# A change to a kernel

A Trainium2 kernel in raw Bass. Each change is traced through the code before it is run; then its result is given, and at the end why.

## The inputs

From the reference program:

~~~python
D_MODEL = 2048
BATCH = 1
SEQ = 256
DEPTH = 1
DEC_BATCH = 8
DEC_SEQ = 4
PAST_LEN = 1024
PAGE_SIZE = 128
HEAD_DIM_A = 128
N_HEADS_A = D_MODEL // 256
C_A = N_HEADS_A * HEAD_DIM_A
IDX_HEADS = 8
IDX_DIM = 64
TOPK_MAX = 256
Q_BLOCK = 32
HEAD_B = 64
N_HEADS_B = D_MODEL // 128
C_B = N_HEADS_B * HEAD_B
D_DECAY = 64
D_AAA = 64
D_GATE = 160
LNX_EPS = 64e-5
D_FF = -(-8 * D_MODEL // (3 * 256)) * 256
ROPE_THETA = 500000.0
ROPE_FRACTION = 4
NORM_EPS = 1e-6
COLS_A = [C_A, C_A, C_A, IDX_HEADS * IDX_DIM, IDX_DIM, IDX_HEADS, D_MODEL, D_MODEL]
COLS_B = [C_B, C_B, C_B, D_DECAY, D_AAA, D_GATE]
N_IN_A = 3 * C_A + IDX_HEADS * IDX_DIM + IDX_DIM + IDX_HEADS + 2 * D_MODEL
N_IN_B = 3 * C_B + D_DECAY + D_AAA + D_GATE
kernel_name = 'hybrid_dsa_rwkv7_decoder_step'
~~~

The reference program's inputs, by name, type and shape:

~~~text
x_prompt: float32 [1, 256, 2048]
x_sample: float32 [8, 4, 2048]
cache_k: float32 [1, 80, 128, 8, 128]
cache_v: float32 [1, 80, 128, 8, 128]
cache_kidx: float32 [1, 80, 128, 64]
state_wkv: float32 [1, 8, 16, 64, 64]
state_shift: float32 [1, 8, 2048]
page_table: int32 [8, 8]
g_mix: float32 [1, 2048]
w_in: float32 [1, 2048, 11112]
mu_b: float32 [1, 3360]
w0: float32 [1, 1024]
w2: float32 [1, 64, 1024]
a0: float32 [1, 1024]
a2: float32 [1, 64, 1024]
g2: float32 [1, 160, 1024]
k_k: float32 [1, 1024]
k_a: float32 [1, 1024]
r_k: float32 [1, 16, 64]
lnx_w: float32 [1, 1024]
lnx_b: float32 [1, 1024]
w_pa: float32 [1, 1024, 2048]
w_pb: float32 [1, 1024, 2048]
w_o: float32 [1, 2048, 2048]
g_ffn: float32 [1, 2048]
w_gate: float32 [1, 2048, 5632]
w_up: float32 [1, 2048, 5632]
w_down: float32 [1, 5632, 2048]
g_final: float32 [2048]
~~~

## The kernel

This version passes the check below. Parts that the changes do not touch are left out, as marked.

~~~python
from contextlib import ExitStack
import numpy as np
import concourse.bass as bass
from concourse import mybir
F32 = mybir.dt.float32
F32R = mybir.dt.float32r
I32 = mybir.dt.int32
ALU = mybir.AluOpType
ACT = mybir.ActivationFunctionType
AX = mybir.AxisListType
P = 128
DM, SEQ, NB, NS, PAST, PAGE = 2048, 256, 8, 4, 1024, 128
NSAMP = NB * NS
NT = SEQ + NSAMP
NX = NT + NB
KT = DM // P
HA, DH = 8, 128
IH, IDIM = 8, 64
HB, DB = 16, 64
CT = HB * DB // P
# ... lines 21 to 24 left out
CH = 32
NCH = SEQ // CH
# ... lines 27 to 29 left out
SCALE = DH ** -0.5
# ... lines 31 to 37 stand in the diff
_at = 0
for _n, _w in (("ident", 128), ("ones", 128), ("blk", 128), ("cosA", NT), ("sinA", NT),
               ("cosI", NT), ("sinI", NT), ("gmask", 64), ("negtri", 512),
               ("negblk", 36), ("spread", 128), ("wmask", 128), ("dmask", 32), ("oneseq", NB + 1), ("pick", NSAMP), ("own", 1),
# ... lines 42 to 52 left out
def constants():
    c = np.zeros((P, NCONST), np.float32)
    def put(name, a):
        at, w = CONST[name]
        c[: a.shape[0], at:at + a.shape[1]] = a
# ... lines 58 to 61 left out
    for name, d, reps in (("A", DH, 1), ("I", IDIM, 2)):
# ... lines 63 to 70 left out
        put("cos" + name, np.tile(cos, (reps, 1)))
        put("sin" + name, np.tile(sin, (reps, 1)))
    s, t = np.arange(CH)[:, None], np.arange(CH)[None, :]
    put("gmask", np.tile(np.concatenate([s < t, s <= t], 1).astype(np.float32), (4, 1)))
    q, k = np.arange(SEQ)[:, None], np.arange(SEQ)[None, :]
    put("negtri", np.where(k > q, NEG, 0.0).reshape(2, P, SEQ).transpose(1, 0, 2).reshape(P, -1))
    b, tt = np.arange(NSAMP) // NS, np.arange(NSAMP) % NS
# ... lines 78 to 84 stand in the diff
    put("dmask", (tt[:, None] == tt[None, :]).astype(np.float32))
    put("oneseq", (b[:, None] == np.arange(NB)[None, :]).astype(np.float32))
    put("pick", np.tile(np.eye(NSAMP), (4, 1)))
    put("own", np.concatenate([np.arange(NSAMP) // (2 * NS) == g for g in range(4)])[:, None])
    first = np.concatenate([np.arange(SEQ) % CH, np.arange(NSAMP) % NS])
    put("keep", np.tile((first != 0).astype(np.float32), (P, 1)))
    same = (s // NS == t // NS)
    put("smask", np.tile(np.concatenate([same & (s < t), same & (s <= t)], 1).astype(np.float32), (4, 1)))
    put("eyeb", np.tile(np.concatenate([np.eye(CH), np.zeros((CH, CH))], 0), (2, 1)))
    put("krow", np.tile(np.repeat([0.0, 1.0], CH), 2)[:, None])
    put("seqm", np.tile((b[:, None] == np.arange(NB)[None, :]).astype(np.float32), (4, 1)))
    return c
def program(nc, wst, wdn, xT, cst_d, prm_d, lora_d, kT_d, v_d, ki_d, wkv_d, pt_d, o_y, o_k, o_v, o_ki, o_wkv,
            o_shift, o_wkvs):
    with ExitStack() as ctx:
# ... lines 100 to 104 left out
        def sem(name):
            if name not in sems:
                sems[name] = ctx.enter_context(nc.semaphore(name))
            return sems[name]
# ... lines 109 to 111 left out
        ar = sb("arena", [P, 35520])
        ptab = sb("ptab", [1, NB * NPG], I32)
        small = sb("small", [P, 1420])
        def c_(name):
            at, w = CONST[name]
            return cst[:, at:at + w]
        def p_(name, j, n=1):
            at, w = PRM[name]
            return prm[:, at + j:at + j + n]
        def area(at, *shape):
            n = int(np.prod(shape))
            v = ar[:, at:at + n]
            if len(shape) == 2:
                v = v.rearrange("p (a b) -> p a b", b=shape[1])
            if len(shape) == 3:
                v = v.rearrange("p (a b c) -> p a b c", b=shape[1], c=shape[2])
            return v
        R, K, VP = area(0, CT, NT), area(2304, CT, NT), area(4608, CT, CH + NT)
        V = VP[:, :, CH:]
        AA, DEC, KK, BV = area(7168, CT, NT), area(9472, CT, NT), area(11776, CT, NT), area(14080, CT, NT)
        ARt, BKt = area(16384, NCH, CT, 64), area(20480, NCH, CT, 64)
        KA, Q, VA = area(24576, HA, NT), area(26880, HA, NT), area(29184, HA, NT)
        KQ = area(24576, 2 * HA, NT)
        QI, KI, WI = area(31488, 4, NT), area(32640, NT), area(32928, NT)
# ... lines 136 to 140 left out
        LORA = area(20480 + 1024 + 2 * NT, 1024)
        SW = area(20480 + 2048 + 2 * NT, NT)
        DIF = area(20480 + 2048 + 3 * NT, NT)
        RK = area(0, 2 * CT, NT)
# ... lines 145 to 150 left out
        SST, GS9 = area(10496, CT, NB, DB), area(14592, CT, 64)
        SBK9, SV9, BR9 = area(21504, CT, 2, 64), area(22528, CT, 2, 64), area(23552, CT, DB)
        UV9, GSI = area(3596, CT, DB), area(4108, CT, CH)
        XS9, DX9, YS9 = area(15104, CT, DB), area(15616, CT, DB), area(16128, CT, CH)
        UM = [area(33216 + 1024 * n, 2, NB, DB) for n in range(2)]
        UPD = [area(at, 2, NB * DB) for at in (9472, 15104, 1540, 27168)]
        SCP = area(0, 2, SEQ)
        SCS = area(512, PAST + NS)
        RL, RL2 = area(2568, 512), area(3080, 2, SEQ)
        KIB = [area(at, 2, PAST) for at in (33216, 24576, 26624)]
# ... lines 161 to 171 left out
        SG = sml(2, NT)
        MP = sml(2, SEQ)
        ps = [ctx.enter_context(nc.psum_tensor(f"ps{i}", [P, 512], F32)) for i in range(8)]
# ... lines 175 to 193 left out
        G2 = area(9472, 2, 1024)
# ... lines 195 to 214 left out
        def over(name, base, at, shape, dt=F32R):
# ... lines 216 to 249 left out
        def _(sp):
            def unit(slot, u):
# ... lines 252 to 256 left out
            def units(a, b, load, shift=0):
                turns = (b - a) // 4
                if turns:
                    with sp.Fori(0, turns) as i:
                        for s in range(4):
                            sp.wait_ge(sem("unit_read"), i * 4 + (a + s - 3))
                            load((a + s) % 4, i * 4 + (a + s - shift))
                for u in range(a + 4 * turns, b):
                    sp.wait_ge(sem("unit_read"), u - 3)
                    load(u % 4, u - shift)
# ... lines 267 to 278 left out
            sp.dma_start(LORA, lora_d[0]).then_inc(sem("lora_in"), 16)
            units(4, 8, unit)
            sp.wait_ge(sem("const_in"), 32)
            def ki_pages(pair):
                for a in range(2):
                    for p in range(NPG):
                        at = (2 * pair + a) * NPG + p
                        page = sp.value_load(ptab[0:1, at:at + 1], min_val=0, max_val=POOL - 1)
# ... lines 287 to 298 stand in the diff
            def first_keys(p0, p1):
# ... lines 300 to 306 left out
            def k_half(pages, half, p0=0, p1=NPG):
                w = slice(half * HA // 2 * P, (half + 1) * HA // 2 * P)
# ... lines 309 to 315 stand in the diff
            first_keys(4, NPG)
            units(U_GA + 2, U_GA + 3, unit)
# ... lines 318 to 364 left out
        def _(pe):
            mm, tr = nc.tensor.matmul, nc.tensor.transpose
            ident, ones, blk = c_("ident"), c_("ones"), c_("blk")
            def arrived(u0, s, i):
                pe.wait_ge(sem(f"w_in{(u0 + s) % 4}"), i * 16 + 16 * ((u0 + s) // 4 + 1))
            def tile(u0, s, i, rhs, n, k0=0, k1=KT):
                u = i * 4 + (u0 + s)
                if k0 == 0:
                    arrived(u0, s, i)
                    pe.wait_ge(sem("bank_free"), u + 1)
                slot, out = (u0 + s) % 4, ps[(u0 + s) % 2][:, 0:n]
                for k in range(k0, k1):
                    ins = mm(out, ring[:, slot, k, :], rhs(k), start=(k == 0), stop=(k == KT - 1))
                if k1 == KT:
                    ins.then_inc(sem("unit_read"), 1)
            def fill(u0, g0, g1):
                while g0 < g1:
                    k0 = g0 % KT
                    k1 = min(KT, k0 + g1 - g0)
                    tile(u0 + g0 // KT, 0, 0, h_tok, NT, k0, k1)
                    g0 += k1 - k0
            def tiles(u0, u1, rhs, n):
                pe.wait_ge(sem("bank_free"), u0 + 2)
                turns = (u1 - u0) // 4
                if turns > 1:
                    with pe.Fori(0, turns) as i:
                        for s in range(4):
                            tile(u0, s, i, rhs, n)
                else:
                    turns = 0
                for u in range(u0 + 4 * turns, u1):
                    tile(u, 0, 0, rhs, n)
            def first_unit(u0, s, i):
                u = i * 4 + (u0 + s)
                pe.wait_ge(sem("first_split"), u + 1)
                pe.wait_ge(sem("bank_free"), u + 1)
# ... lines 401 to 406 left out
                ins.then_inc(sem("unit_read"), 1)
            h_tok = (lambda k: hT[:, k, 0:NT])
# ... lines 409 to 415 left out
                    ins.then_inc(sem("unit_read"), 1)
# ... lines 417 to 426 left out
            pe.sem_inc(sem("bank_free"), 2)
            pe.sem_inc(sem("chunk_done"), 1)
            pe.wait_ge(sem("dve_chain"), 1)
# ... lines 430 to 458 left out
            pe.wait_ge(sem("bank_free"), 3)
# ... lines 460 to 463 left out
            with pe.Fori(0, (U_IDX - U_RKV) // 4) as i:
                for s in range(4):
                    first_unit(U_RKV, s, i)
# ... lines 467 to 476 stand in the diff
            pe.wait_ge(sem("dve_stage"), 1)
            for j in range(CT):
                pe.wait_ge(sem("lora_out"), min(16, 13 + j))
# ... lines 480 to 495 stand in the diff
                if c >= 2:
                    pe.wait_ge(sem("gram_out"), c - 1)
                bk, ark = (BKt[:, c], ARt[:, c]) if c < NCH else (BK9, AR9)
                for h in range(HB):
                    at, j = 64 * (h % 2), h // 2
# ... lines 501 to 511 stand in the diff
                if n >= 4 and n % 2 == 0:
                    pe.wait_ge(sem("pidx_relu"), n - 2)
                at = 64 * (h % 2)
                mm(ps[(2, 3, 4, 7)[n % 4]][:, 0:SEQ], QI[at:at + 64, h // 2, qt * P:(qt + 1) * P], KI[at:at + 64, 0:SEQ],
# ... lines 516 to 531 left out
                ins.then_inc(sem("sidx_sum"), 1)
# ... lines 533 to 540 stand in the diff
                if j == CT - 1:
                    ins.then_inc(sem("sample_pe"), 1)
            def sample_step(n):
                if n == 0:
                    pe.wait_ge(sem("sample_act"), 4)
# ... lines 546 to 551 left out
                    pe.wait_ge(sem("sample_act"), 10)
# ... lines 553 to 557 left out
                    pe.wait_ge(sem("sample_act"), 14)
# ... lines 559 to 566 left out
                    pe.wait_ge(sem("sample_act"), 10 + 2 * n)
# ... lines 568 to 578 left out
                    pe.wait_ge(sem("sample_act"), 22)
# ... lines 580 to 584 left out
                if n >= 7:
                    pe.wait_ge(sem("sample_act"), 31 + 10 * (n - 7))
                    for jj in range(2):
                        for at in (0, 64):
                            ins = mm(ps[5 + jj][at:at + 64, :], BR9[at:at + 64, 2 * (n - 7) + jj, :],
# ... lines 590 to 596 stand in the diff
            for b in range(NB):
                a, pair = b % 2, b // 2
# ... lines 599 to 650 stand in the diff
                    tr(ps[4 + j // 4][:, (j % 4) * P:(j % 4 + 1) * P], SBK[:, j].rearrange("p a n -> p (a n)"), ident)
                for j in range(CT):
# ... lines 653 to 659 stand in the diff
                pe.wait_ge(sem("state"), n + 1)
# ... lines 661 to 667 left out
                for h in range(HB):
                    row, j, out = x_out(h)
# ... lines 670 to 676 stand in the diff
                    row, j = 64 * (h % 2), h // 2
# ... lines 678 to 684 stand in the diff
                    row, j = 64 * (h % 2), h // 2
# ... lines 686 to 691 left out
                for h in range(HB):
                    row, j = 64 * (h % 2), h // 2
# ... lines 694 to 703 stand in the diff
                for h in range(4):
                    tr(ps[2 + 2 * t][:, h * P:(h + 1) * P], VA[:, h, t * P:(t + 1) * P], ident)
            for h in range(HA):
                ins = tr(ps[6 + h // 4][0:NSAMP, (h % 4) * P:(h % 4 + 1) * P], VA[:, h, SEQ:NT], ident)
# ... lines 708 to 713 left out
            def pscore(n):
                qt, h = n // HA, n % HA
# ... lines 716 to 730 left out
            def pvalue(n):
                qt, h = n // HA, n % HA
# ... lines 733 to 739 left out
            def y_turn(n):
                if n == 1:
                    pe.wait_ge(sem("bank_free"), U_GA + 2)
                for q in range(4):
# ... lines 744 to 749 left out
                    if n in (3, 4):
                        j = 4 * (n - 3) + q
                        pe.wait_ge(sem("g2_in"), 32)
                        pe.wait_ge(sem("mean_out"), min(CT, 7 + j))
# ... lines 754 to 760 stand in the diff
                        pe.wait_ge(sem("act_stage"), 4)
# ... lines 762 to 786 left out
            for n in range(2 * HA + 3):
# ... lines 788 to 800 left out
                if n == 2 * HA:
                    pe.wait_ge(sem("mx_done"), NB)
                    pe.wait_ge(sem("ps_out"), 2 * HA)
                    tr(ps[2][0:NB, 0:P], MXC, ident).then_inc(sem("mxT"), 1)
# ... lines 805 to 810 left out
            def weights_turn(b):
# ... lines 812 to 815 left out
                tr(bank[0:NSAMP, 2 * P:2 * P + NSAMP], ER[0:NSAMP, b, 2 * P:], ident[0:NSAMP, 0:NSAMP]).then_inc(
# ... lines 817 to 861 left out
            pe.wait_ge(sem("bank_free"), U_MIX + 2)
# ... lines 863 to 877 left out
                    ins.then_inc(sem("unit_read"), 1)
# ... lines 879 to 885 left out
                    ins.then_inc(sem("unit_read"), 1)
# ... lines 887 to 896 left out
                    ins.then_inc(sem("unit_read"), 1)
# ... lines 898 to 914 left out
                ins.then_inc(sem("unit_read"), 1)
# ... lines 916 to 931 left out
                    ins.then_inc(sem("unit_read"), 1)
# ... lines 933 to 939 left out
        def _(act):
# ... lines 941 to 946 left out
            def first_h_high(g):
                act.wait_ge(sem(f"x_in{g}"), 16)
                for k in range(4 * g, 4 * g + 4):
                    fn(H_HI1[:, k, 0:NT], XT[:, k, 0:NT], ACT.Copy, scale=p_("g_mix", k)).then_inc(
# ... lines 951 to 953 left out
            act.wait_ge(sem("dve_chain"), 1)
# ... lines 955 to 965 left out
            act.wait_ge(sem("unit_read"), 1)
# ... lines 967 to 969 left out
            def previous(u, par):
                act.wait_ge(sem("bank_free"), u + 3)
# ... lines 972 to 974 left out
                fn(pv[:, 1:SEQ], bank[:, 0:SEQ - 1], ACT.Copy).then_inc(sem("previous"), 1)
                fn(out[:, :, 1:NS], now[:, :, 0:NS - 1], ACT.Copy).then_inc(sem("previous"), 1)
                fn(out[:, :, 0:1], bank[:, NT:NX].rearrange("p (b t) -> p b t", t=1), ACT.Copy).then_inc(
                    sem("previous"), 1)
            for u in range(3):
                if u:
                    act.wait_ge(sem("unit_read"), u + 1)
                    first_high(u + 2)
                if u == 2:
# ... lines 984 to 989 stand in the diff
                for s in range(4):
                    act.wait_ge(sem("unit_read"), i * 4 + (U_RKV + s + 1))
                    first_high(U_RKV + s + 2, i, 4)
                    act.wait_ge(sem("mixed"), i * 4 + (U_RKV + s - 1))
                    previous(i * 4 + (U_RKV + s), (U_RKV + s) % 2)
            for u in range(U_IDX - 4, U_IDX):
                act.wait_ge(sem("unit_read"), u + 1)
                if u + 2 < U_IDX:
                    first_high(u + 2)
                act.wait_ge(sem("mixed"), u - 1)
# ... lines 1000 to 1016 stand in the diff
                    u = evicted[0]
                    dst = (VA, KA, Q)[u // HA][:, u % HA, :]
                    act.wait_ge(sem("unit_read"), U_VKQ + u + 1)
                    fn(dst, ps[(U_VKQ + u) % 2][:, 0:NT], ACT.Copy).then_inc(sem("bank_free"), 1)
                    evicted[0] += 1
            def prompt_relu(n):
                act.wait_ge(sem("pidx"), n + 1)
# ... lines 1024 to 1030 stand in the diff
                fn(QS[64 * a:64 * a + 64].rearrange("p b (j a t) -> p b j a t", a=2, t=NS)[:, :, :, a, :],
                   QI[64 * a:64 * a + 64, :, SEQ:NT].rearrange("p j (b t) -> p b j t", t=NS),
                   ACT.Copy).then_inc(sem("qs_done"), 1)
            def halves(dst, n0):
                for a in range(2):
                    fn(dst[64 * a:64 * a + CH], ps[n0][64 * a:64 * a + CH, :].rearrange("p (j c) -> p j c", c=DB),
                       ACT.Copy).then_inc(sem("sample_act"), 1)
# ... lines 1038 to 1042 left out
                       ACT.Copy).then_inc(sem("sample_act"), 1)
            def masked(q):
                for b in range(NB):
                    fn(UM[q % 2][:, :, b, :], UV9[:, 2 * q:2 * q + 2, :], ACT.Copy,
                       scale=c_("seqm")[:, b:b + 1]).then_inc(sem("sample_act"), 1)
            def sample_step(n):
# ... lines 1049 to 1069 left out
                       ACT.Copy).then_inc(sem("sample_act"), 1)
                    act.wait_ge(sem("sample_act"), 22)
# ... lines 1072 to 1074 left out
                if n >= 7:
                    act.wait_ge(sem("sample_pe"), n + 2)
                    for jj in range(2):
                        fn(UPD[n - 7][:, jj, :], ps[5 + jj][:, :], ACT.Copy).then_inc(sem("sample_act"), 1)
# ... lines 1079 to 1095 left out
            for a in range(2):
                fn(SBK9[:, :, a, :], BK9, ACT.Copy).then_inc(sem("sample_act"), 1)
                fn(SV9[:, :, a, CH:], VP[:, :, CH + SEQ:], ACT.Copy).then_inc(sem("sample_act"), 1)
# ... lines 1099 to 1102 left out
                fn(RL, ps[2][:, :], ACT.Relu).then_inc(sem("sidx_relu"), 1)
# ... lines 1104 to 1110 stand in the diff
                act.wait_ge(sem(f"gram_stored{par}"), 16 * NCH // 2)
            act.wait_ge(sem("ar_stored"), 16)
            stage_b(0)
            stage_a(0)
# ... lines 1115 to 1130 stand in the diff
                        fn(SCS[0:NSAMP, half * 512:(half + 1) * 512], ps[3 + half][0:NSAMP, :], ACT.Copy).then_inc(
                            sem("scs_out"), 1)
# ... lines 1133 to 1150 stand in the diff
            act.wait_ge(sem("bank_free"), U_VKQ + 2 + HA)
            act.dma_start(o_v, VA).then_inc(sem("v_out"), 16)
            def turned(dst, n0, rows):
# ... lines 1154 to 1159 left out
            def chunk(n, at):
                act.wait_ge(sem("turned"), n + 1)
                turned(UV, 2, CH)
                turned(BR, 4, 0)
# ... lines 1164 to 1189 stand in the diff
            act.wait_ge(sem("vrows"), 2)
# ... lines 1191 to 1199 left out
            def queries(b):
                fn(QZD, Q[:, :, SEQ + b * NS:SEQ + (b + 1) * NS], ACT.Copy, scale=SCALE).then_inc(sem("qb_done"), 1)
            act.wait_ge(sem("qz_zero"), 1)
            queries(0)
            for n in range(2 * HA + 3):
# ... lines 1205 to 1217 left out
                for m in range(8):
                    if n >= 7 and 11 * (n - 7) < KT * (m + 1) <= 11 * (n - 6):
                        act.wait_ge(sem("unit_read"), U_GA + m + 1)
                        fn(GA[:, m, :], ps[(U_GA + m) % 2][:, 0:NT], ACT.Copy).then_inc(sem("bank_free"), 1)
# ... lines 1222 to 1240 left out
            def mix_high(u, i=0):
                act.wait_ge(sem(f"w_in{u % 4}"), i * 16 + 16 * (u // 4 + 1))
                fn(MW_HI[:, (u - U_MIX) % 2], ring[:, u % 4].rearrange("p k c -> p (k c)"), ACT.Copy).then_inc(
# ... lines 1244 to 1246 left out
            for b in range(NB):
                fn(ER[:, b, :], ER[:, b, :], ACT.Exp, bias=NMX[:, b:b + 1], accum_out=SUMC[:, b:b + 1]).then_inc(
                    sem("ex_done"), 1)
            def sequence(b):
                def gate():
                    act.wait_ge(sem("unit_read"), U_GA + 9 + b)
                    fn(GA[:, b + 8, :], ps[(U_GA + b) % 2][:, 0:NT], ACT.Copy).then_inc(sem("bank_free"), 1)
# ... lines 1254 to 1270 left out
            with act.Fori(0, KT // 2) as i:
                for s in range(2):
# ... lines 1273 to 1275 left out
                    act.wait_ge(sem("unit_read"), i * 4 + (U_MIX + 2 * s + 1))
                    fn(SGB[:, s, :], ps[3 * s][:, 0:NT], ACT.Sigmoid).then_inc(sem("gates"), 1)
                    mix_high(U_MIX + 2 * s + 2, i)
                    act.wait_ge(sem("unit_read"), i * 4 + (U_MIX + 2 * s + 2))
# ... lines 1280 to 1291 left out
            for m in range(KT):
                u = U_O + m
                act.wait_ge(sem("unit_read"), u + 1)
# ... lines 1295 to 1299 left out
                fn(H_HI[:, m, :], X1[:, m, :], ACT.Copy, scale=p_("g_ffn", m)).then_inc(sem("h_high"), 1)
# ... lines 1301 to 1304 left out
            def product(i, t, n=KT * P):
                act.wait_ge(sem("unit_read"), i * 4 + (U_FF + 2 * t + 1))
# ... lines 1307 to 1309 left out
                act.wait_ge(sem("unit_read"), i * 4 + (U_FF + 2 * t + 2))
# ... lines 1311 to 1319 left out
            for m in range(KT):
                for u in range(U_DOWN + 4 * m, U_DOWN + 4 * m + 4):
                    act.wait_ge(sem("unit_read"), u + 1)
# ... lines 1323 to 1326 left out
                fn(XG[:, m, :], XF[:, m, :], ACT.Copy, scale=p_("g_final", m)).then_inc(sem("weighted"), 1)
# ... lines 1328 to 1330 left out
        def _(dve):
            tt, ts, stt, cp, red = (nc.vector.tensor_tensor, nc.vector.tensor_scalar, nc.vector.scalar_tensor_tensor,
# ... lines 1333 to 1365 left out
            cp(SQ[:, 0, :], ps[7][:, 0:NT]).then_inc(sem("squares"), 1)
# ... lines 1367 to 1370 left out
            def scaled(u):
                dve.wait_ge(sem("unit_read"), u + 1)
                tt(NRM[:, u % 2, :], ps[u % 2][:, 0:NX], RSX, ALU.mult).then_inc(sem("bank_free"), 1)
            def mix(u, dst):
                dve.wait_ge(sem("previous"), u * 3 + 3)
                if u:
                    dve.wait_ge(sem("mixed"), u)
                now = NRM[:, u % 2, 0:NT]
                ch(tt(DIF, PV[:, u % 2, :], now, ALU.subtract))
                stt(dst, DIF, p_("mu", u), now, ALU.mult, ALU.add).then_inc(sem("mixed"), 1)
            def flat(a):
                return a.rearrange("p a n -> p (a n)")
            for u in range(U_IDX):
# ... lines 1384 to 1386 left out
                if u < 3:
                    dst = (SW, SG[:, 0, :], SG[:, 1, :])[u]
                elif u < U_RKV + 2 * CT:
                    dst = RK[:, u - U_RKV, :]
# ... lines 1391 to 1396 stand in the diff
                if u == 3 + KT // 2:
                    ch(cp(LAST[:, :, 0:1], hT[:, :, SEQ - 1:SEQ]))
                    cp(LAST[:, :, 1:], hT[:, :, SEQ:NT].rearrange("p k (b t) -> p k b t", t=NS)[:, :, :, NS - 1]).then_inc(
                        sem("h_done"), 1)
            dve.wait_ge(sem("mixed"), U_IDX)
# ... lines 1402 to 1415 left out
            tt(AA, AA, bc(p_("r_k", 0, CT), full), ALU.mult).then_inc(sem("dve_stage"), 1)
# ... lines 1417 to 1437 left out
            for j in range(CT):
                dve.wait_ge(sem("norm"), CT + j + 1)
                tt(AA[:, j, :], V[:, j, :], ps[2 + j % 4][:, 0:NT], ALU.mult).then_inc(sem("bonus_out"), 1)
# ... lines 1441 to 1460 left out
            tt(GS9, ps[2 + NCH % 2][:, :].rearrange("p (j n) -> p j n", n=64),
               c_("smask").unsqueeze(1).broadcast_to([P, CT, 64]), ALU.mult).then_inc(sem("gram_out"), 1)
            dve.wait_ge(sem("gram_out"), NCH + 1)
            stt(GSI, GS9[:, :, 0:CH], c_("krow"), c_("eyeb").unsqueeze(1).broadcast_to([P, CT, CH]), ALU.mult,
# ... lines 1465 to 1471 stand in the diff
            tt(IDXT, IDXT, ROPI, ALU.add).then_inc(sem("rope_idx_out"), 1)
            dve.wait_ge(sem("wi"), 1)
            ch(ts(WR, ps[6][:, 0:2 * IH].rearrange("p (a h) -> p a h", h=IH), WI_SCALE, None, ALU.mult))
            stt(WSM, ps[6][:, 64:64 + NSAMP].unsqueeze(1).broadcast_to([P, 4, NSAMP]), WI_SCALE,
                c_("wmask").rearrange("p (n t) -> p n t", t=NSAMP), ALU.mult, ALU.mult).then_inc(sem("wi_out"), 1)
            def prompt_sum(n):
                qt, h = n // IH, n % IH
# ... lines 1479 to 1482 left out
                stt(acc, RL2[:, n % 2, :], WR[:, qt, h:h + 1],
                    c_("negtri")[:, qt * SEQ:(qt + 1) * SEQ] if h == 0 else acc, ALU.mult, ALU.add).then_inc(
# ... lines 1485 to 1497 left out
            dve.wait_ge(sem("pidx_sum"), 2 * IH)
# ... lines 1499 to 1507 left out
            def rotate(n):
                dve.wait_ge(sem("bank_free"), U_VKQ + 2 + HA + 2 * n + 2)
# ... lines 1510 to 1515 left out
                dve.wait_ge(sem("sample_act"), (41, 51, 61, 63)[q])
# ... lines 1517 to 1525 left out
            def chunk(n):
                last = n == NCH - 1
                if last:
                    prompt_largest()
                else:
                    largest()
                dve.wait_ge(sem("x_done"), n + 1)
                cp(XS[64:64 + CH], ps[2][64:64 + CH, :].rearrange("p (h c) -> p h c", c=64)).then_inc(sem("x_out"), 1)
                if last:
                    ch(ts(MP, SCP, -2e38, NEG, ALU.is_gt, ALU.mult))
                    ch(tt(MP, MP, c_("negtri").rearrange("p (a n) -> p a n", n=SEQ), ALU.add))
                else:
                    largest()
                dve.wait_ge(sem("u_done"), n + 1)
                cp(UV[64:64 + CH], ps[4][64:64 + CH, :].rearrange("p (h c) -> p h c", c=64)).then_inc(sem("u_out"), 1)
                if n:
                    rotate(n - 1)
                else:
                    largest()
                if last:
                    ch(ts(scs, scs, -2e38, NEG, ALU.is_gt, ALU.mult))
                else:
                    largest()
                dve.wait_ge(sem("chunk_done"), n + 2)
                ch(tt(ST, ST, ps[7][:, :].rearrange("p (j n) -> p j n", n=64), ALU.add))
                tt(ST, ST, PC[:, :, n:n + 1].broadcast_to([P, CT, 64]), ALU.mult).then_inc(sem("state"), 1)
                if n < 4:
                    update(n)
                if not last:
                    largest()
                    prompt_largest()
                if 4 <= n < NCH - 1:
                    largest()
# ... lines 1559 to 1567 left out
            def y_turn(n):
# ... lines 1569 to 1571 left out
                for j in range(4 * (n - 1), 4 * n):
                    if n in (1, 2):
                        dve.wait_ge(sem("mean"), j + 1)
                        stt(YD[:, j, :], ps[j % 2][:, 0:NT], -1.0 / DB, YT[:, j, :], ALU.mult, ALU.add).then_inc(
# ... lines 1576 to 1579 left out
                for j in range(4 * (n - 5), 4 * (n - 4)):
                    if n in (5, 6):
                        dve.wait_ge(sem("var"), j + 1)
                        ts(Y2[:, j, :], ps[j % 2][:, 0:NT], 1.0 / DB, LNX_EPS, ALU.mult, ALU.add).then_inc(
# ... lines 1584 to 1597 left out
            tt(MSK[0:NSAMP, 0, 2 * P:].rearrange("p (b t) -> p b t", t=NS),
               scs[:, PAST:].unsqueeze(1).broadcast_to([NSAMP, NB, NS]),
               c_("negblk")[0:NSAMP, NS:].rearrange("p (b t) -> p b t", t=NS), ALU.add).then_inc(sem("dve_stage"), 1)
# ... lines 1601 to 1663 left out
                    dve.wait_ge(sem("unit_read"), U_GA + 16)
# ... lines 1665 to 1681 left out
            with dve.Fori(0, KT // 2) as i:
                ch.enter(i, 4)
                for s in range(2):
# ... lines 1685 to 1687 left out
                    dve.wait_ge(sem("unit_read"), i * 4 + (U_MIX + 2 * s + 2))
# ... lines 1689 to 1709 left out
                dve.wait_ge(sem("unit_read"), u + 1)
# ... lines 1711 to 1725 left out
            def product(i, t, n=KT * P):
                dve.wait_ge(sem("unit_read"), i * 4 + (U_FF + 2 * t + 1))
                tt(GT, ps[(2 * t + 2) % 4][:, 0:NT], RS, ALU.mult).then_inc(sem("scaled"), 1)
                low(U_FF + 2 * t + 2, i * 4 + (2 * t + 3), 0, n)
                dve.wait_ge(sem("unit_read"), i * 4 + (U_FF + 2 * t + 2))
# ... lines 1731 to 1748 left out
                dve.wait_ge(sem("unit_read"), U_DOWN + 4 * m + 4)
# ... lines 1750 to 1760 left out
        def _(pool):
# ... lines 1762 to 1785 left out
            pool.dma_start(o_ki, KI[0:IDIM, :]).then_inc(sem("wkv_out"), 16)
# ... lines 1787 to 1794 left out
            pool.wait_ge(sem("state"), NCH + 1)
# ... lines 1796 to 1802 stand in the diff
            pool.wait_ge(sem("oa_out"), NB + 1)
            pool.wait_ge(sem("unit_read"), U_O - 1)
# ... lines 1805 to 1809 left out
            pool.wait_ge(sem("unit_read"), U_DOWN)
# ... lines 1811 to 1816 left out
def kernel(**inputs):
# ... lines 1818 to 1827 left out
    n_in_a = w_in.shape[1] - 3360
# ... lines 1829 to 1837 stand in the diff
    ffu = np.stack([tiles_of(a["w_gate"][0]), tiles_of(a["w_up"][0])], 1).reshape(2 * FT, P, -1)
    wst = np.concatenate([tiles_of(small), tiles_of(wb[:, :3072]), tiles_of(idx), tiles_of(wa[:, 2048:3072]),
                          tiles_of(wa[:, 1024:2048]), tiles_of(wa[:, :1024]), tiles_of(ga),
                          mixu, tiles_of(a["w_o"][0]), ffu], 0)
    wd = a["w_down"][0].reshape(4, FQ, P, KT, P).transpose(3, 0, 2, 1, 4).reshape(4 * KT, P, FQ * P)
# ... lines 1843 to 1854 stand in the diff
    kic = np.concatenate([kic, kic], 1)
    wkv = a["state_wkv"][0].reshape(NB, CT, 2, DB, DB).transpose(2, 4, 1, 0, 3).reshape(P, CT, NB, DB)
    ins = dict(wst=wst, wdn=wd, xT=xT, cst=constants(), prm=prm, lora=lora, kT=kT, v=vc, ki=kic, wkv=wkv,
# ... lines 1858 to 1873 left out
    ki = o["ki"].T
# ... lines 1875 to 1882 left out
~~~

## The check

Each version is built for the chip and then run in the instruction-level simulator with its race detector on. The run must end, and the outputs must be finite and agree with the reference within bounds. A version can fail by a data race, a semaphore race, a deadlock, NaN or inf, wrong values, a read of memory that it has not written, or a refusal by the build. The simulator fills memory that was never written with NaN and refuses most reads of bytes that still belong to an earlier tile. The race detector takes semaphore waits and drains, with what follows from them, as order. Queue order serves between TensorE's matmuls and transposes, except in the row-tile case below; on another engine it does not order a compute instruction's write after an earlier compute instruction's read, whatever the distance. It also counts as data races, when nothing orders them, two engines on one PSUM bank and 32-partition quadrant, reads included; two matmuls from different row tiles of one tiling mode into one bank and quadrant; and two Pool instructions in which different Q7 cores both read or both write the same 16 partitions, the cores being counted from each operand's start partition. A wait on an engine's compute instruction covers its earlier compute instructions. Most reads of SBUF or PSUM bytes last written under another tensor's name are refused, padding included.

## Change 1, to the kernel above

~~~diff
--- before.py
+++ after.py
@@ -31,7 +31,7 @@
 WI_SCALE = IH ** -0.5 * IDIM ** -0.5
 NEG, TAKEN = -1e30, -3e38
 E_HALF = float(np.exp(-0.5))
-U_SMALL, U_RKV, U_IDX, U_VKQ, U_GA, U_MIX, U_O, U_FF = 0, 3, 27, 33, 57, 73, 105, 121
+U_SMALL, U_RKV, U_IDX, U_VKQ, U_GA, U_MIX, U_O, U_FF = 0, 3, 27, 31, 55, 71, 103, 119
 U_DOWN = U_FF + 2 * FT
 U_END = U_DOWN + 4 * KT
 CONST = {}
@@ -78,7 +78,7 @@
     future = np.where(np.arange(NS)[None, :] > tt[:, None], NEG, 0.0)
     other = np.where((b[:, None] != b[None, :]) | (tt[None, :] > tt[:, None]), NEG, 0.0)
     put("negblk", np.concatenate([future, other], 1))
-    put("spread", np.tile(np.repeat(np.eye(IH), NS, axis=1), (1, 4)))
+    put("spread", np.concatenate([np.zeros((64, P)), np.tile(np.repeat(np.eye(IH), NS, axis=1), (1, 4))], 0))
     row, own = np.arange(P), np.arange(NSAMP)
     put("wmask", np.concatenate([(own[None, :] // NS == 2 * n + (row[:, None] // NSAMP) % 2)
                                  & (own[None, :] % NS == row[:, None] % NS) for n in range(4)], 1).astype(np.float32))
@@ -287,12 +287,12 @@
                         sp.dma_start(KIB[pair % 3][:, a, p * P:(p + 1) * P], ki_d[bass.ds(page, 1)].rearrange(
                             "a p n -> p (a n)")).then_inc(sem(f"ki_in{pair % 3}"), 16)
             ki_pages(0)
-            units(8, U_VKQ + 7, unit)
+            units(8, U_VKQ + 9, unit)
             for c in range(NCH):
                 sp.wait_ge(sem("gram_out"), c + 1)
                 sp.dma_start(gram_d[c], GS[:, c % 2, :]).then_inc(sem(f"gram_stored{c % 2}"), 16)
             ki_pages(1)
-            units(U_VKQ + 7, U_VKQ + 9, unit)
+            units(U_VKQ + 9, U_VKQ + 11, unit)
             ki_pages(2)
             sp.wait_ge(sem("sidx"), 1)
             ki_pages(3)
@@ -309,7 +309,7 @@
                 for p in range(p0, p1):
                     sp.dma_start(KP[1][p // 2][:, p % 2, w], kT_d[bass.ds(pages[p], 1)].rearrange(
                         "a p n -> p (a n)")[:, w]).then_inc(sem(f"k_in{half}"), 16)
-            units(U_VKQ + 9, U_GA + 1, unit)
+            units(U_VKQ + 11, U_GA + 1, unit)
             sp.wait_ge(sem("wkvs_out"), 16)
             first_keys(0, 4)
             units(U_GA + 1, U_GA + 2, unit)
@@ -467,10 +467,12 @@
             pe.wait_ge(sem("lora_in"), 16)
             pe.wait_ge(sem("act_stage"), 1)
             for j in range(2 * CT):
+                if j % 4 == 0 and j:
+                    fill(U_IDX, j // 2 - 2, j // 2)
                 if j >= 4:
                     pe.wait_ge(sem("lora_out"), j - 3)
-                at = 64 * (j // CT)
-                mm(ps[2 + j % 4][:, 0:NT], LORA[at:at + 64, (j % CT) * P:(j % CT + 1) * P], SW[at:at + 64, :],
+                at = 64 * (j % 2)
+                mm(ps[2 + j % 4][:, 0:NT], LORA[at:at + 64, (j // 2) * P:(j // 2 + 1) * P], SW[at:at + 64, :],
                    start=True, stop=True).then_inc(sem("lora"), 1)
             pe.wait_ge(sem("const_in"), 32)
             pe.wait_ge(sem("h_done"), 1)
@@ -480,16 +482,19 @@
                 if j >= 4:
                     pe.wait_ge(sem("norm_out"), j - 3)
                 mm(ps[2 + j % 4][:, 0:NT], blk, BV[:, j, :], start=True, stop=True).then_inc(sem("norm"), 1)
-            tiles(U_IDX, U_VKQ, h_tok, NT)
+            fill(U_IDX, 6, 4 * KT)
+            def vkq(t0, t1):
+                fill(U_VKQ, t0 + 32, t1 + 32)
+            vkq(-32, 0)
             pe.wait_ge(sem("dve_stage"), 2)
             pe.wait_ge(sem("norm_out"), CT)
             for j in range(CT):
                 if j == 4:
-                    fill(U_VKQ, 0, KT)
+                    vkq(0, KT)
                 if j >= 4:
                     pe.wait_ge(sem("bonus_out"), j - 3)
                 mm(ps[2 + j % 4][:, 0:NT], blk, AA[:, j, :], start=True, stop=True).then_inc(sem("norm"), 1)
-            fill(U_VKQ, KT, 56)
+            vkq(KT, 56)
             pe.wait_ge(sem("dve_stage"), 5)
             pe.wait_ge(sem("bonus_out"), CT)
             for c in range(NCH + 1):
@@ -501,11 +506,11 @@
                     ins = mm(ps[2 + c % 2][at:at + 64, j * 64:(j + 1) * 64],
                              bk[at:at + 64, j, :], ark[at:at + 64, j, :], start=True, stop=True)
                 ins.then_inc(sem("gram"), 1)
-                fill(U_VKQ, 56 + c, 57 + c)
-            fill(U_VKQ, 65, 75)
+                vkq(56 + c, 57 + c)
+            vkq(65, 75)
             for qt in range(2):
-                tr(ps[6][:, qt * IH:(qt + 1) * IH], WI[0:IH, qt * P:(qt + 1) * P], ident[0:IH, 0:IH])
-            mm(ps[6][:, 64:64 + NSAMP], c_("spread")[0:IH, :], WI[0:IH, SEQ:NT], start=True,
+                tr(ps[6][:, qt * IH:(qt + 1) * IH], WI[64:64 + IH, qt * P:(qt + 1) * P], ident[64:64 + IH, 64:64 + IH])
+            mm(ps[6][:, 64:64 + NSAMP], c_("spread")[64:64 + IH, :], WI[64:64 + IH, SEQ:NT], start=True,
                stop=True).then_inc(sem("wi"), 1)
             def prompt_scores(n):
                 qt, h = n // IH, n % IH
@@ -533,8 +538,8 @@
             first = ps[7][:, :].rearrange("p (j u b t) -> p j u b t", u=2, b=NB, t=NS)
             both = AR9.rearrange("p j (u b t) -> p j u b t", u=2, b=NB, t=NS)
             def state_term(j):
-                for at in (0, 64):
-                    for b in range(NB):
+                for b in range(NB):
+                    for at in (0, 64):
                         ins = mm(first[at:at + 64, j, :, b, :], SST[at:at + 64, j, b, :],
                                  both[at:at + 64, j, :, b, :], start=(j == 0 and b == 0), stop=False,
                                  skip_group_check=True)
@@ -590,7 +595,7 @@
                                      UM[(n - 7) % 2][at:at + 64, jj].rearrange("p b n -> p (b n)"),
                                      start=True, stop=True)
                     ins.then_inc(sem("sample_pe"), 1)
-            fill(U_VKQ, 75, 79)
+            vkq(75, 79)
             pe.wait_ge(sem("gram_out"), NCH + 1)
             pe.wait_ge(sem("wi_out"), 1)
             pe.wait_ge(sem("qs_done"), 2)
@@ -599,52 +604,52 @@
                 ins = mm(ps[5][32 * a:32 * a + 32, pair * NS:(pair + 1) * NS], QS[:, b, :],
                          KI[:, SEQ + b * NS:SEQ + (b + 1) * NS], start=True, stop=True)
             ins.then_inc(sem("self"), 1)
-            fill(U_VKQ, 79, 83)
+            vkq(79, 83)
             scores(0)
             pe.wait_ge(sem("self_relu"), 1)
             for n in range(4):
                 ins = mm(ps[5][0:NSAMP, 16:16 + NS], WSM[0:64, n, :], RLS[0:64, n, :],
                          start=(n == 0), stop=(n == 3), skip_group_check=True)
             ins.then_inc(sem("self"), 1)
-            fill(U_VKQ, 83, 85)
+            vkq(83, 85)
             scores_sum(0)
             pe.wait_ge(sem("states_in"), 16)
             for j in range(CT):
                 if j == 4:
                     sample_step(0)
                 state_term(j)
-                fill(U_VKQ, 85 + 2 * j, 87 + 2 * j)
+                vkq(85 + 2 * j, 87 + 2 * j)
                 if j in (2, 5):
                     scores(1 + j // 3)
                 if j in (3, 6):
                     scores_sum(j // 3)
-            fill(U_VKQ, 101, 104)
+            vkq(101, 104)
             sample_step(1)
-            fill(U_VKQ, 104, 110)
+            vkq(104, 110)
             sample_step(2)
             for n in range(3, 7):
-                fill(U_VKQ, 98 + 4 * n, 102 + 4 * n)
+                vkq(98 + 4 * n, 102 + 4 * n)
                 if n == 5:
                     scores_sum(3)
                 sample_step(n)
                 if n == 3:
                     scores(3)
-            fill(U_VKQ, 126, 131)
+            vkq(126, 131)
             sample_step(7)
-            fill(U_VKQ, 131, 135)
+            vkq(131, 135)
             sample_step(8)
-            fill(U_VKQ, 135, 139)
+            vkq(135, 139)
             sample_step(9)
             pe.wait_ge(sem("scs_out"), 2)
             for n in range(2 * IH):
                 prompt_scores(n)
                 if n % 2 == 1 and n < 14:
-                    fill(U_VKQ, 138 + n, 140 + n)
+                    vkq(138 + n, 140 + n)
                 if n == 5:
                     sample_step(10)
-            at_tile = 153
+            at_tile = 185
             def chunk(n, at):
-                fill(U_VKQ, at, at + 5)
+                fill(U_VKQ, at, at + 4)
                 pe.wait_ge(sem("sbk_in"), 32 * (n + 1))
                 pe.wait_ge(sem("sv_done"), 2 * n + 2)
                 for j in range(CT):
@@ -653,7 +658,7 @@
                     ins = tr(ps[2 + j // 4][:, (j % 4) * P:(j % 4 + 1) * P], SV[:, j].rearrange("p a n -> p (a n)"),
                              ident)
                 ins.then_inc(sem("turned"), 1)
-                fill(U_VKQ, at + 5, at + 12)
+                fill(U_VKQ, at + 4, at + 10)
                 pe.wait_ge(sem("sgr_in"), 16 * (n + 1))
                 pe.wait_ge(sem("sar_in"), 16 * (n + 1))
                 pe.wait_ge(sem("turned_out"), 8 * n + 8)
@@ -670,7 +675,7 @@
                     ins = mm(out, SGR[row + CH:row + 64, j, 0:CH], UV[row + CH:row + 64, j, :], start=False,
                              stop=(h >= HB - 2), tile_position=(row + CH, row), skip_group_check=True)
                 ins.then_inc(sem("x_done"), 1)
-                fill(U_VKQ, at + 12, at + 18)
+                fill(U_VKQ, at + 10, at + 15)
                 pe.wait_ge(sem("sti_in"), 32 * (n + 1))
                 pe.wait_ge(sem("x_out"), 2 * n + 2)
                 for h in range(HB):
@@ -678,7 +683,7 @@
                     ins = mm(ps[4][row:row + CH, j * 64:(j + 1) * 64], STI[row:row + CH, j, :], XS[row:row + CH, j, :],
                              start=True, stop=True)
                 ins.then_inc(sem("u_done"), 1)
-                fill(U_VKQ, at + 18, at + 22)
+                fill(U_VKQ, at + 15, at + 19)
                 pe.wait_ge(sem("u_out"), 2 * n + 2)
                 pe.wait_ge(sem("y_out_of_bank"), n + 1)
                 for h in range(HB):
@@ -694,10 +699,10 @@
                     ins = mm(ps[7][row:row + 64, j * 64:(j + 1) * 64], BR[row:row + 64, j, :], UV[row:row + 64, j, :],
                              start=True, stop=True)
                 ins.then_inc(sem("chunk_done"), 1)
-                fill(U_VKQ, at + 22, min(at + 29, 3 * HA * KT))
+                fill(U_VKQ, at + 19, min(at + 25, 3 * HA * KT))
             pe.wait_ge(sem("sample_act"), 63)
             for n in range(NCH):
-                chunk(n, at_tile + 29 * n)
+                chunk(n, at_tile + 25 * n)
             pe.wait_ge(sem("state"), NCH + 1)
             pe.wait_ge(sem("y_out_of_bank"), NCH + 1)
             for t in range(2):
@@ -754,7 +759,7 @@
                         if j >= 2:
                             pe.wait_ge(sem("gate_out"), j - 1)
                         mm(out, G2[:, 0, j * P:(j + 1) * P], SG[:, 0, :], start=True, stop=False)
-                        mm(out, G2[0:32, 1, j * P:(j + 1) * P], SG[0:32, 1, :], start=False, stop=True).then_inc(
+                        mm(out, G2[:, 1, j * P:(j + 1) * P], SG[:, 1, :], start=False, stop=True).then_inc(
                             sem("gate"), 1)
                     if n in (5, 6):
                         j = 4 * (n - 5) + q
@@ -984,6 +989,7 @@
                     act.wait_ge(sem("mixed"), 1)
                 previous(u, u % 2)
             act.wait_ge(sem("mixed"), 3)
+            act.wait_ge(sem("index_rows"), 3)
             fn(SW[0:64, :], SW[0:64, :], ACT.Tanh).then_inc(sem("act_stage"), 1)
             ch(fn(SG, SG, ACT.Sigmoid))
             with act.Fori(0, 5) as i:
@@ -1000,17 +1006,16 @@
                 previous(u, u % 2)
             for j in range(2 * CT):
                 act.wait_ge(sem("lora"), j + 1)
-                dst, bias = (DEC[:, j, :], p_("w0", j)) if j < CT else (AA[:, j - CT, :], p_("a0", j - CT))
+                dst, bias = ((AA if j % 2 else DEC)[:, j // 2, :], p_("a0" if j % 2 else "w0", j // 2))
                 fn(dst, ps[2 + j % 4][:, 0:NT], ACT.Sigmoid, bias=bias).then_inc(sem("lora_out"), 1)
             act.wait_ge(sem("lora_out"), 2 * CT)
             fn(DEC, DEC, ACT.Exp, scale=-E_HALF).then_inc(sem("act_stage"), 1)
             act.wait_ge(sem("norm_out"), CT)
             fn(BV, BV, ACT.Sqrt).then_inc(sem("act_stage"), 1)
-            for j in range(6):
+            for j in range(4):
                 u = U_IDX + j
                 act.wait_ge(sem("unit_read"), u + 1)
-                dst = QI[:, j, :] if j < 4 else (KI if j == 4 else WI)
-                fn(dst, ps[u % 2][:, 0:NT], ACT.Copy).then_inc(sem("bank_free"), 1)
+                fn(QI[:, j, :], ps[u % 2][:, 0:NT], ACT.Copy).then_inc(sem("bank_free"), 1)
             evicted = [0]
             def evict(done):
                 while KT * (evicted[0] + 1) <= done:
@@ -1024,7 +1029,7 @@
                 if n >= 2:
                     act.wait_ge(sem("pidx_sum"), n - 1)
                 fn(RL2[:, n % 2, :], ps[(2, 3, 4, 7)[n % 4]][:, 0:SEQ], ACT.Relu).then_inc(sem("pidx_relu"), 1)
-            evict(71)
+            evict(71 + 32)
             act.wait_ge(sem("dve_stage"), 5)
             act.wait_ge(sem("rope_idx_out"), 1)
             for a in range(2):
@@ -1104,7 +1109,7 @@
             act.wait_ge(sem("self"), 1)
             fn(RLS[0:64].rearrange("p n t -> p (n t)"), ps[5][0:64, 0:4 * NS], ACT.Relu).then_inc(sem("self_relu"), 1)
             scores_relu(0)
-            evict(81)
+            evict(81 + 32)
             act.wait_ge(sem("self"), 2)
             fn(SCS[0:NSAMP, PAST:], ps[5][0:NSAMP, 16:16 + NS], ACT.Copy).then_inc(sem("self_relu"), 1)
             for par in range(2):
@@ -1115,16 +1120,16 @@
             scores_relu(1)
             sample_step(0)
             scores_relu(2)
-            evict(101)
+            evict(101 + 32)
             act.wait_ge(sem("sample_pe"), 2)
             for a in range(2):
                 fn(SV9[:, :, a, 0:CH], ps[7][:, :].rearrange("p (j u t) -> p j u t", u=2, t=CH)[:, :, 0, :],
                    ACT.Copy).then_inc(sem("sample_act"), 1)
             sample_step(1)
-            evict(110)
+            evict(110 + 32)
             sample_step(2)
             for n in range(3, 7):
-                evict(102 + 4 * n)
+                evict(102 + 4 * n + 32)
                 if n == 5:
                     act.wait_ge(sem("sidx_sum"), 4)
                     for half in range(2):
@@ -1133,18 +1138,18 @@
                 sample_step(n)
                 if n == 3:
                     scores_relu(3)
-            evict(131)
+            evict(131 + 32)
             sample_step(7)
-            evict(135)
+            evict(135 + 32)
             sample_step(8)
-            evict(139)
+            evict(139 + 32)
             sample_step(9)
             for n in range(2 * IH):
                 prompt_relu(n)
-                evict(min(140 + n, 153))
+                evict(min(140 + n, 153) + 32)
                 if n == 5:
                     sample_step(10)
-            at_tile = 153
+            at_tile = 185
             act.wait_ge(sem("inv_stored"), 32 * NCH)
             stage_inverse(0)
             values(0)
@@ -1164,26 +1169,26 @@
                 if n < NCH - 1:
                     stage_b(n + 1)
                     values(n + 1)
-                evict(at + 12)
+                evict(at + 10)
                 act.wait_ge(sem("x_done"), n + 1)
                 fn(XS[0:CH], ps[2][0:CH, :].rearrange("p (h i) -> p h i", i=64), ACT.Copy).then_inc(sem("x_out"), 1)
-                evict(at + 18)
+                evict(at + 15)
                 act.wait_ge(sem("u_done"), n + 1)
                 fn(UV[0:CH], ps[4][0:CH, :].rearrange("p (h i) -> p h i", i=64), ACT.Copy).then_inc(sem("u_out"), 1)
                 if n < NCH - 1:
                     stage_inverse(n + 1)
-                evict(at + 22)
+                evict(at + 19)
                 act.wait_ge(sem("chunk_done"), n + 2)
                 fn(YT[:, :, n * CH:(n + 1) * CH], ps[6][:, 0:CT * CH].rearrange("p (j t) -> p j t", t=CH),
                    ACT.Copy).then_inc(sem("y_out_of_bank"), 1)
                 if n < NCH - 1:
                     stage_a(n + 1)
-                evict(min(at + 29, 3 * HA * KT))
+                evict(min(at + 25, 3 * HA * KT))
             act.sem_inc(sem("y_out_of_bank"), 1)
             act.wait_ge(sem("sample_act"), 63)
             fn(YT[:, :, SEQ:NT], YS9, ACT.Copy).then_inc(sem("sample_act"), 1)
             for n in range(NCH):
-                chunk(n, at_tile + 29 * n)
+                chunk(n, at_tile + 25 * n)
             act.wait_ge(sem("vrows"), 1)
             for t in range(2):
                 fn(VR[:, t, 0:512], ps[2 + 2 * t][:, :], ACT.Copy).then_inc(sem("vrows_out"), 1)
@@ -1391,6 +1396,11 @@
                 else:
                     dst = V[:, u - U_RKV - 2 * CT, :]
                 mix(u, dst)
+                if u == 2:
+                    dve.wait_ge(sem("mixed"), 3)
+                    cp(KI[0:64], SG[0:64, 1, :]).then_inc(sem("index_rows"), 1)
+                    nc.vector.stream_shuffle(KI[64:P], SG[0:64, 1, :], list(range(32))).then_inc(sem("index_rows"), 1)
+                    cp(WI[64:64 + IH], SG[64:64 + IH, 1, :]).then_inc(sem("index_rows"), 1)
                 if 3 <= u < 3 + KT // 2:
                     for k in range(2 * (u - 3), 2 * (u - 2)):
                         ch(normed(k))
@@ -1465,7 +1475,8 @@
                 ALU.add).then_inc(sem("gram_out"), 1)
             swap_idx = [i ^ 8 if i < 16 else i for i in range(32)]
             swap_head = [i ^ 16 for i in range(32)]
-            dve.wait_ge(sem("bank_free"), U_IDX + 2 + 5)
+            dve.wait_ge(sem("bank_free"), U_IDX + 2 + 4)
+            dve.wait_ge(sem("index_rows"), 3)
             ch(nc.vector.stream_shuffle(flat(ROPI), flat(IDXT), swap_idx))
             ch(tt(ROPI, ROPI, c_("sinI").unsqueeze(1).broadcast_to([P, 5, NT]), ALU.mult))
             ch(tt(IDXT, IDXT, c_("cosI").unsqueeze(1).broadcast_to([P, 5, NT]), ALU.mult))
@@ -1796,7 +1807,7 @@
             pool.dma_start(o_wkv, ST).then_inc(sem("wkv_out"), 16)
             pool.wait_ge(sem("ss_done"), 2)
             pool.dma_start(G2[:, 0, :], lora_d[1]).then_inc(sem("g2_in"), 16)
-            pool.dma_start(G2[0:32, 1, :], lora_d[2, 0:32]).then_inc(sem("g2_in"), 16)
+            pool.dma_start(G2[:, 1, :], lora_d[2]).then_inc(sem("g2_in"), 16)
             for b in range(NB):
                 pool.wait_ge(sem("sc_out"), b + 1)
                 pool.dma_start(sc_d[b], SCST).then_inc(sem("sc_stored"), 16)
@@ -1829,9 +1840,9 @@
     wa, wb = w_in[:, :n_in_a], w_in[:, n_in_a:]
     def padded(w, n):
         return np.concatenate([w, np.zeros((w.shape[0], n - w.shape[1]), f32)], 1)
-    small = padded(wb[:, 3072:], 3 * P)
     ki, wi = wa[:, 3584:3648], wa[:, 3648:3656]
-    idx = np.concatenate([wa[:, 3072:3584], ki, ki, padded(wi, P)], 1)
+    small = np.concatenate([wb[:, 3072:3328], ki, padded(wi, 32), wb[:, 3328:]], 1)
+    idx = wa[:, 3072:3584]
     ga, gb = wa[:, 3656:5704], wa[:, 5704:]
     pa, pb = tiles_of(a["w_pa"][0]), tiles_of(a["w_pb"][0])
     mixu = np.stack([tiles_of(gb), np.concatenate([pa, pb], 2)], 1).reshape(2 * KT, P, -1)
@@ -1843,12 +1854,12 @@
     x = np.concatenate([a["x_prompt"][0], a["x_sample"].reshape(NSAMP, DM), a["state_shift"][0]], 0)
     xT = x.T.reshape(KT, P, NX).transpose(1, 0, 2)
     mu = a["mu_b"][0]
-    mu = np.concatenate([mu[3072:], np.zeros(3 * P - 288, f32), mu[:3072]])
+    mu = np.concatenate([mu[3072:3328], np.zeros(96, f32), mu[3328:], mu[:3072]])
     prm = np.concatenate([cols(a["g_mix"]), cols(a["g_ffn"]), cols(a["g_final"]), cols(mu)]
                          + [cols(a[n]) for n in ("w0", "a0", "k_k", "k_a", "r_k", "lnx_w", "lnx_b")], 1)
     g2 = a["g2"][0]
     lora = np.stack([np.concatenate([a["w2"][0], a["a2"][0]], 0), g2[:P],
-                     np.concatenate([g2[P:], np.zeros((2 * P - 160, 1024), f32)], 0)], 0)
+                     np.concatenate([np.zeros((2 * P - 160, 1024), f32), g2[P:]], 0)], 0)
     kT = a["cache_k"][0].transpose(0, 3, 2, 1).reshape(POOL, P, HA * P)
     vc = a["cache_v"][0].reshape(POOL, P, HA * P)
     kic = a["cache_kidx"][0].transpose(0, 2, 1)
~~~

### Trace

1. Hunks in order.
- Unit table: U_VKQ 33→31, and every later base drops by 2.
- `spread`: moves to rows 64..71.
- SP `units` bounds: only +2 relative offsets.
- PE lora loop: row tile alternates by `j % 2`; three `fill(U_IDX, …)` calls move inside it.
- `tiles(U_IDX…)` becomes `fill` plus `vkq(-32, 0)`; `vkq` adds 32.
- WI transposes and the spread matmul: rows 64..71, bank ps[6].
- `state_term`: loops swapped, ps[7].
- `at_tile` 153→185; chunk stride 29→25, with splits 4, 10, 15, 19, 25.
- Gate matmul and G2 load: all 128 rows.
- ACT: waits `index_rows`, new lora order, four QI evictions, `evict(+32)`.
- DVE: KI and WI copied at u == 2; rope wait changed.
- Host: columns, mu and lora repacked.

2. Do the host layouts agree? `small` has 256 + 64 + 32 + 32 = 384 columns. Unit 2 therefore holds ki in rows 0..63, wi in 64..71, zeros to 95, and the last gate columns in 96..127. mu has 96 zeros there, so `stt(dst, DIF, p_("mu", u), now, …)` yields `now`. The third plane of lora has 96 zero rows and then 32 rows of g2. Sigmoid of the index rows is finite, so the 128-row gate matmul adds zeros. It closes.

3. Index rows. `dve.wait_ge(sem("mixed"), 3)` precedes the three copies, and ACT waits `index_rows` 3 before `fn(SG, SG, ACT.Sigmoid)` overwrites SG. The shuffle takes 64 rows to 64 rows by an identity mask, from quadrants 0–1 to quadrants 2–3. The Trainium skill's GPSIMD engine page says any-quadrant routing needs at most 32 active partitions; an aligned identity stream does not visibly need that routing, though the lines do not prove it. KI and WI (arena 32640..33216) are now written at unit 2. Whether an early split buffer occupies that range lies in lines left out.

4. Lora loop. Bank 2 + j%4 always sees the same parity, so j and j+4 share both row tile and bank; `lora_out` j-3 orders reuse. ACT sends odd j to AA with a0 and even j to DEC with w0, matching LORA rows 64.. and 0... Does the early `fill` read hT before `h_done`? Its first trip has u = 27 and waits `bank_free` 28, which is 2 plus `scaled(0..25)`. `scaled(25)` follows the `h_done` instruction (u = 11) on DVE, so hT is covered.

5. Bank accounting. 27 scaled plus 4 QI evictions make 31 = U_VKQ. The rope wait U_IDX+2+4 = 33 means all 31 units are out. Unit 33 waits `bank_free` 34, met when `evict(103)` releases unit 31; that call stands directly after the QI loop. Its sixth eviction needs group 96, and `vkq(64, 65)` at c = 8 supplies it. No cycle appears.

6. SP. `units(8, U_VKQ + 9)` still ends at 40, then 42. `vkq(t)` addresses absolute unit 33 + t/16, as before, so weight arrival is unchanged. The end is 185 + 200 = 385, capped at 384.

7. Row tiles. WI reads at row 64 with the matching ident slice; both ps[6] writes use row tile 64. `state_term` writes quadrants 0–1 from rows 0.. and 2–3 from rows 64.., so the swap never puts two row tiles in one bank and quadrant. `start` at b == 0 still comes first in each half.

8. Although absolute units keep their weight slots, each destination now arrives two units earlier. KA[0] (24576) is index 8, done at group 144. `evict(102 + 4*3 + 32)` = 146 releases it at n = 3. KIB[1] lives at 24576, and ACT has already passed `scores_relu(1)` and `scores_relu(2)`, which consume the PE results of those pairs. KIB[1] closes.

9. Q overlays UPD[3]: `UPD = [area(at, …) for at in (9472, 15104, 1540, 27168)]`, and Q starts at 26880, so Q[1] starts at 26880 + 288 = 27168 exactly. Q[1] is index 17, complete at group 288. When is UPD[3] finished with? DVE's `if n < 4: update(n)` calls `update(3)` in chunk 3, after that chunk's `state` increment; the wait table `(41, 51, 61, 63)[q]` shows that update waits for the ACT-written UPD[q].

10. Old timing: chunk 4 began at 153 + 116 = 269, and at+18 = 287 < 288, so Q[1] was evicted by `evict(at + 22)`, after ACT's `u_done` 5. That needs `x_out` 10, hence DVE's chunk-4 copy into XS, later than `update(3)` on DVE. It was ordered.

11. New timing: chunk 4 begins at 285. Chunk 3 ends with `evict(285)`, 17 units, so index 16 is the last. In chunk 4, `fill(285, 289)` completes index 17 and `evict(295)` copies it into Q[1], before ACT's `x_done` wait. What orders this after `update(3)`? ACT has waited `chunk_done` 5 and `turned` 5. DVE also starts its state add from `chunk_done` 5, then the multiply, then `update(3)`. PE's wait on `state` 5 comes after `fill(at + 4, at + 10)`, while unit 17 finished before `turned`. Even that wait would not cover `update(3)`, which follows the increment.

12. Could a hidden wait close it? Bodies of `stage_a`, `stage_b`, `values` and `update` are left out. The printed ACT and PE waits up to `evict(at + 10)` reach DVE only as far as `u_out` of chunk 3. No printed line orders ACT's write after DVE's read of 27168..27456.

13. Other shifted consumers: `rotate(n-1)` needs group 128 + 32n; by at+15 = 200 + 25n it is there (n = 7: 352 against 375). UPD[0..2] lie outside KA, Q and VA.

14. Weighing: layouts, counts and bank order hold. The firm suspect is the ACT write of Q[1] in chunk 4 against DVE's use of UPD[3] in `update(3)`, whose ordering was supplied by the old eviction point and is absent at the new one. The unseen early tenants of KI and WI and the shuffle's legality are smaller risks. The forecast is a data race.

Verdict before the run: it fails with a data race (chance of passing: 24 in 100).

### Result

The version failed with a data race.

~~~text
RaceCondition: Single-core race (core 0)
WRITE(arena) without proper synchronization with prior op READ(arena) which is DVE instruction #411, but this WRITE is only synchronized with DVE instructions through #402.
Prior Instruction I-10822 : DVE TensorTensor wait:S[sample_act]>=63 out=[dt.float32@arena_set+13568:[[35520, 128], [1, 1024]]] in=[dt.float32@arena_set+13568:[[35520, 128], [1, 1024]], dt.float32@arena_set+27168:[[35520, 128], [1, 1024]]] op=AluOpType.add  update:S[dve_chain]++1
Current Instruction I-9147 : ACT Activation wait:S[unit_read]>=49 out=[dt.float32@arena_set+27168:[[35520, 128], [1, 288]]] in=[dt.float32@ps0_set:[[512, 128], [1, 288]], 0, 1, 0] func=ActivationFunctionType.Copy  update:S[bank_free]++1
~~~

## Trying a fix

Step 11 found it: the WRITE I-9147 waits `unit_read` 49, index 17, and fills Q[1] at 27168; the READ I-10822 is `update(3)`, DVE #411, while ACT reaches only #402. The repair must put indices 17 onward behind chunk 4's `u_done`, as step 10 describes.

~~~diff
--- before.py
+++ after.py
@@ -1170,8 +1170,8 @@
                     stage_b(n + 1)
                     values(n + 1)
-                evict(at + 10)
+                evict(at if n == 4 else at + 10)
                 act.wait_ge(sem("x_done"), n + 1)
                 fn(XS[0:CH], ps[2][0:CH, :].rearrange("p (h i) -> p h i", i=64), ACT.Copy).then_inc(sem("x_out"), 1)
-                evict(at + 15)
+                evict(at if n == 4 else at + 15)
                 act.wait_ge(sem("u_done"), n + 1)
                 fn(UV[0:CH], ps[4][0:CH, :].rearrange("p (h i) -> p h i", i=64), ACT.Copy).then_inc(sem("u_out"), 1)
~~~

In chunk 4 both early calls become evict(285), which has nothing left to release. Index 17 leaves after `u_done` 5, which needs `x_out` 10 and so DVE past `update(3)`. PE fills only to 304 by at + 19, and index 19 starts there, so it does not starve; `rotate(3)` needs just 16 evictions. The remaining risks are the unprinted tenants of KI and WI, the stream shuffle, and any later race that this one hid. Chance of passing: 70 in 100.

The patched version passed the check.

The run confirms that deferring index 17 to `evict(at + 19)`, after the `u_done` wait, clears the race; the patched version was not run on a chip. It cures the fault by real order and keeps the change's layout and strides. It gives up the early release of index 17 in chunk 4. The try's "must" is too strict: any ACT wait that covers `update(3)` would do, and it need not be `u_done`. For instance, an ACT wait for `x_out` 10 ahead of `evict(at + 15)` could serve there in place of that line's deferral.

## Why change 1 failed

The race detector's rule decides: a write after an earlier read on another engine needs a semaphore wait that covers the read. Before the change, chunk 4's `evict(at + 22)` stood behind `u_done` 5, and so behind DVE's copy that follows `update(3)`. A chip could be harmed too: the Trainium skill's architecture page calls unsynchronised concurrent access to the same memory a real hazard, though this version was not run on a chip.

The trace in hindsight. The forecast was right. Steps 9 to 11 decided it: the address match, the old eviction behind `u_done` 5, and the new `evict(295)` ahead of any wait that covers `update(3)`.

Step 5 is false in one place: "`vkq(64, 65)` at c = 8 supplies it". The sixth eviction needs groups 0 to 95, and group 95 is t = 63, so `vkq(63, 64)` at c = 7 supplies it; the finding there stands.

Step 12 rested on left-out bodies; the message confirms that no hidden wait closes the gap. The doubts about the early KI and WI copies and the shuffle are settled for the simulator, since the patched version keeps those lines.

To carry over. When fill and evict counts are re-split so that tiles finish in earlier places, recompute for each destination that overlays another buffer which eviction call now writes it, and check that the waits before that call still cover the old buffer's last reads and writes.
